# A change to a kernel

A Trainium2 kernel in raw Bass. Each change is traced through the code before it is run; then its result is given, and at the end why.

## The inputs

From the reference program:

~~~python
D_MODEL = 1024
BATCH = 1
SEQ = 512
DEPTH = 2
HEAD_DIM = 64
BLOCK = 128
SWA_HEADS = D_MODEL // (2 * HEAD_DIM)
SWA_KV_HEADS = SWA_HEADS // 4
SWA_GROUP = SWA_HEADS // SWA_KV_HEADS
WINDOW = 128
RWKV_HEADS = D_MODEL // (2 * HEAD_DIM)
RWKV_DIM = RWKV_HEADS * HEAD_DIM
DECAY_LORA = 64
ICLR_LORA = 64
GATE_LORA = 128
FOX_HEADS = D_MODEL // HEAD_DIM
FOX_DIM = FOX_HEADS * HEAD_DIM
D_FF = 2816
PLE_DIM = 256
N_EVEN = (DEPTH + 1) // 2
N_ODD = DEPTH // 2
NORM_EPS = 1e-6
GN_EPS = 64e-5
L2_EPS = 1e-12
SWA_Q = SWA_HEADS * HEAD_DIM
SWA_KV = SWA_KV_HEADS * HEAD_DIM
SWA_COLS = SWA_Q + 2 * SWA_KV
RWKV_COLS = 3 * RWKV_DIM + DECAY_LORA + ICLR_LORA + GATE_LORA
RWKV_SPLITS = [RWKV_DIM, 2 * RWKV_DIM, 3 * RWKV_DIM,
               3 * RWKV_DIM + DECAY_LORA, 3 * RWKV_DIM + DECAY_LORA + ICLR_LORA]
EVEN_IN = SWA_COLS + RWKV_COLS
EVEN_OUT = SWA_Q + RWKV_DIM
FOX_IN = 3 * FOX_DIM + FOX_HEADS
kernel_name = "hybrid_swa_rwkv7_fox_macaron"
~~~

The reference program's inputs, by name, type and shape:

~~~text
x: float32 [1, 512, 1024]
p: float32 [2, 1, 512, 256]
ffn1_norm: float32 [2, 1024]
ffn1_w_gu: float32 [2, 1024, 5632]
ffn1_w_down: float32 [2, 2816, 1024]
mix_norm: float32 [2, 1024]
ffn2_norm: float32 [2, 1024]
ffn2_w_gu: float32 [2, 1024, 5632]
ffn2_w_down: float32 [2, 2816, 1024]
ple_norm: float32 [2, 1024]
ple_w_gate: float32 [2, 1024, 1024]
ple_w_proj: float32 [2, 256, 1024]
even_w_in: float32 [1, 1024, 2560]
even_w_out: float32 [1, 1024, 1024]
swa_sinks: float32 [1, 8]
rwkv_mu: float32 [1, 1792]
rwkv_w0: float32 [1, 512]
rwkv_w2: float32 [1, 64, 512]
rwkv_a0: float32 [1, 512]
rwkv_a2: float32 [1, 64, 512]
rwkv_g2: float32 [1, 128, 512]
rwkv_k_k: float32 [1, 512]
rwkv_k_a: float32 [1, 512]
rwkv_r_k: float32 [1, 8, 64]
rwkv_ln_w: float32 [1, 512]
rwkv_ln_b: float32 [1, 512]
fox_w_in: float32 [1, 1024, 3088]
fox_b_f: float32 [1, 16]
fox_w_out: float32 [1, 1024, 1024]
final_norm: float32 [1024]
~~~

## The kernel

This version passes the check below. Parts that the changes do not touch are left out, as marked.

~~~python
import math
from contextlib import ExitStack
import concourse.bass as bass
from concourse import mybir
F32 = mybir.dt.float32
F32R = mybir.dt.float32r
ALU = mybir.AluOpType
ACT = mybir.ActivationFunctionType
AX = mybir.AxisListType
P = 128
T = 512
DM = 1024
DT = DM // P
# ... lines 14 to 16 left out
PLE = 256
FOX_HEADS = 16
# ... lines 19 to 27 left out
NB = T // P
MASKED = 1e30
PT = PLE // P
HD = 64
# ... lines 32 to 60 left out
class Jobs:
    FIRST = 2
    def __init__(self):
        self.tiles = []
        self.phases = {}
    def phase(self, name, tiles):
        self.phases[name] = (len(self.tiles) + self.FIRST, len(tiles))
        self.tiles += tiles
    def of(self, n):
        n -= self.FIRST
        return self.tiles[n] if n < len(self.tiles) else 0
def trunk(nc, dram, out, stages=STAGES):
    ctx = ExitStack()
    with ctx:
        def sb(name, shape, dt=F32, stack=ctx):
            return stack.enter_context(nc.sbuf_tensor(name, shape, dt))
        def sem(name):
            return ctx.enter_context(nc.semaphore(name))
        jobs = Jobs()
        norms = {}
        stage_base = {}
        for st in stages:
            stage_base[st] = len(jobs.tiles) + jobs.FIRST
            norms[st] = len(norms)
# ... lines 85 to 89 left out
            elif st.startswith("ple"):
                jobs.phase(st, [DT + PT] * DT)
# ... lines 92 to 97 left out
        norms["final"] = len(norms)
        mixers = {st: k for k, st in enumerate(s for s in stages if s[:3] in ("fox", "eve"))}
# ... lines 100 to 102 left out
        for st in stages:
# ... lines 104 to 106 left out
        ple_index = {st: k for k, st in enumerate(s for s in stages if s.startswith("ple"))}
        gain_of = {"ffn1": "ffn1_norm", "ffn2": "ffn2_norm", "ple": "ple_norm", "even": "mix_norm",
                   "fox": "mix_norm"}
        vectors = [dram[gain_of[st[:-2]]][int(st[-1])] for st in stages] + [dram["final_norm"]]
        rwkv = {}
        if "even_0" in stages:
            for name in ("mu", "w0", "a0", "k_k", "k_a", "r_k", "ln_w", "ln_b"):
                v = dram["rwkv_" + name][0]
                rwkv[name] = sum(u.shape[0] for u in vectors) // P
                vectors.append(v.rearrange("h d -> (h d)") if name == "r_k" else v)
        VECS = sum(v.shape[0] for v in vectors) // P
        x = sb("x", [P, DT, T])
        vec_rows = sb("vec_rows", [VECS, P])
        vecs = sb("vecs", [P, VECS])
        gains = vecs[:, 0:len(norms) * DT].rearrange("p (n d) -> p n d", d=DT)
# ... lines 122 to 127 stand in the diff
        def view(name, shape, dt=F32):
            with ExitStack() as s:
                if offset[0]:
                    s.enter_context(nc.sbuf_tensor("ahead_of_" + name, [P, offset[0] // 4], F32))
                t = s.enter_context(nc.sbuf_tensor(name, shape, dt))
            offset[0] += -(-4 * math.prod(shape[1:]) // 32) * 32
# ... lines 134 to 136 left out
        act_in, act_out, other, prod, sq, sq_sum, rms, rinv = [
            view(name, [P, T]) for name in "act_in act_out other prod sq sq_sum rms rinv".split()]
        at(W)
        w_raw = [view(f"w_raw{s}", [P, 2 * DT, P]) for s in range(2)]
        w_hi = [view(f"w_hi{s}", [P, 2 * DT, P], F32R) for s in range(2)]
        w_lo = [view(f"w_lo{s}", [P, 2 * DT, P], F32R) for s in range(2)]
# ... lines 143 to 150 left out
        emb_hi = view("emb_hi", [P, PT, T], F32R)
        emb_lo = view("emb_lo", [P, PT, T], F32R)
# ... lines 153 to 156 left out
        rows_in = view("rows_in", [P, T // P, DM])
        rows_out = view("rows_out", [P, T // P, DM])
        scaled = view("scaled", [P, DT, T])
# ... lines 160 to 230 left out
        tmp = [[act_in, act_out, other, prod, sq, sq_sum, rms, rinv], []]
# ... lines 232 to 239 left out
            we.append(view(f"we{q}", [P, 2, NC, C]))
        cum_dram = nc.dram_tensor("cum_dram", [FOX_HEADS, T], F32, kind="Internal").ap()
        bank = [ctx.enter_context(nc.psum_tensor(f"bank{b}", [P, T], F32)) for b in range(8)]
        consts_ready = sem("consts_ready")
        rows_loaded = [sem(f"rows_loaded{b}") for b in range(T // P)]
# ... lines 245 to 250 stand in the diff
        job_done = sem("job_done")
        banks_free = sem("banks_free")
        x_ready = sem("x_ready")
        xn_hi_ready = sem("xn_hi_ready")
        xn_ready = sem("xn_ready")
        sq_ready = sem("sq_ready")
        sq_sum_ready = sem("sq_sum_ready")
        ms_ready = sem("ms_ready")
        rms_ready = sem("rms_ready")
# ... lines 260 to 265 left out
        xt_ready = sem("xt_ready")
        scaled_ready = sem("scaled_ready")
        ot_ready = sem("ot_ready")
        ot_by_vector = sem("ot_by_vector")
        ot_by_scalar = sem("ot_by_scalar")
# ... lines 271 to 274 left out
        emb_ready = sem("emb_ready")
# ... lines 276 to 306 left out
        def each_job(e, name, step, peel_first=False):
            base, count = jobs.phases[name]
            lead = 2 if peel_first else 0
            for j in range(lead):
                step(base + j, j, (base + j) % 2, jobs.of(base + j + 2))
            if count - 2 > lead:
                with e.Fori(0, (count - 2 - lead) // 2) as i:
                    for s in range(2):
                        step(i * 2 + (base + lead + s), i * 2 + (lead + s), (base + lead + s) % 2,
                             jobs.of(base + lead + s + 2))
            for j in range(count - 2, count):
                step(base + j, j, (base + j) % 2, jobs.of(base + j + 2))
        def loads_due(n, slot):
            return 32 * (n // 2) if isinstance(n, int) else n * 16 - 16 * slot
        def load_tiles(e, n, slot, first, tiles, src):
            e.dma_start(w_raw[slot][:, first:first + tiles], src).then_inc(w_loaded[slot], 16)
        def split_hi(act, n, slot, tiles):
            if tiles:
                act.wait_ge(w_loaded[slot], loads_due(n, slot))
                nc.scalar.copy(w_hi[slot][:, 0:tiles], w_raw[slot][:, 0:tiles]).then_inc(w_hi_ready, 1)
        def split_lo(dve, n, slot, tiles):
            if tiles:
                dve.wait_ge(w_hi_ready, n + 1)
                nc.vector.tensor_tensor(w_lo[slot][:, 0:tiles], w_raw[slot][:, 0:tiles],
                                        w_hi[slot][:, 0:tiles].bitcast(F32),
                                        ALU.subtract).then_inc(w_ready, 1)
        def product(dst, slot, first, tiles, hi, lo, before=None):
            for k in range(tiles):
                if before is not None:
                    before(k)
                w = (w_hi[slot][:, first + k], w_lo[slot][:, first + k])
                nc.tensor.matmul(dst, w[0], hi[:, k], start=k == 0, stop=False)
                nc.tensor.matmul(dst, w[1], hi[:, k], start=False, stop=False)
                last = nc.tensor.matmul(dst, w[0], lo[:, k], start=False, stop=k == tiles - 1)
            return last
        def gain_hi(act, norm, d):
            if norm == norms["final"]:
                act.wait_ge(x_ready, d + (DT * norm + 1))
# ... lines 345 to 351 stand in the diff
            if norm == norms["final"]:
                return
            dve.wait_ge(xn_hi_ready, d + (DT * norm + 1))
            nc.vector.scalar_tensor_tensor(xn_lo[:, ds(d)], x[:, ds(d)], gains[:, norm, ds(d)],
                                           xn_hi[:, ds(d)].bitcast(F32), ALU.mult,
                                           ALU.subtract).then_inc(xn_ready, 1)
        def square_sum(pool, norm):
            pool.wait_ge(x_ready, DT * norm + 1)
# ... lines 360 to 370 stand in the diff
            if norm:
                pe.wait_ge(rms_ready, norm)
            nc.tensor.matmul(bank[4][:], ones[:], sq_sum[:], start=True, stop=True).then_inc(ms_ready, 1)
        def root(act, norm):
            act.wait_ge(ms_ready, norm + 1)
            if norm:
                act.wait_ge(rinv_ready, norm)
            nc.scalar.activation(rms[:], bank[4][:], ACT.Sqrt, bias=eps_col[:],
                                 scale=1.0 / DM).then_inc(rms_ready, 1)
        def inverse(dve, norm):
            dve.wait_ge(rms_ready, norm + 1)
            nc.vector.reciprocal(rinv[:], rms[:]).then_inc(rinv_ready, 1)
        def ffn_load(e, st, w_gu, w_down):
            gu = w_gu.rearrange("(k p) f -> p k f", p=P)
            f0 = 0
            for half, tiles in enumerate(HALVES):
                def up(n, j, slot, _):
                    e.wait_ge(w_ready, n - 1)
# ... lines 389 to 391 left out
                each_job(e, f"{st}up{half}", up)
                down_rows = w_down[f0 * P:(f0 + tiles) * P].rearrange("(k p) f -> p k f", p=P)
                def down(n, j, slot, _):
                    e.wait_ge(w_ready, n - 1)
                    for k in (0, tiles // 2):
                        load_tiles(e, n, slot, k, tiles // 2,
                                   down_rows[:, k:k + tiles // 2, ds(j * P, P)])
                each_job(e, f"{st}down{half}", down)
                f0 += tiles
        def ffn_tensor(pe, st):
            norm = norms[st]
            h0 = h_base[st]
# ... lines 404 to 415 stand in the diff
                    first = isinstance(j, int) and j == 0
                    pe.wait_ge(w_ready, n + 1)
                    pe.wait_ge(banks_free, n - 1)
                    product(bank[2 * slot][:], slot, 0, tiles, h_hi, h_lo,
                            (lambda k: pe.wait_ge(h_ready, h0 + k + 1)) if first else None
                            ).then_inc(job_done, 1)
                each_job(pe, f"{st}down{half}", down, peel_first=True)
                h0 += tiles
# ... lines 424 to 429 stand in the diff
                    act.wait_ge(job_done, n + 1)
                    split_hi(act, n + 2, slot, ahead)
                    act.wait_ge(act_in_ready, j + (g0 + 1))
                    nc.scalar.activation(act_out[:], act_in[:], ACT.Silu).then_inc(act_out_ready, 1)
                    act.wait_ge(prod_ready, j + (h0 + 1))
                    nc.scalar.copy(h_hi[:, ds(j)], prod[:]).then_inc(h_hi_ready, 1)
                each_job(act, f"{st}up{half}", up)
                g0 += tiles
                h0 += tiles
                def down(n, j, slot, ahead):
                    if half:
                        gain_hi(act, norm + 1, j)
                    act.wait_ge(job_done, n + 1)
                    split_hi(act, n + 2, slot, ahead)
                each_job(act, f"{st}down{half}", down)
# ... lines 445 to 450 stand in the diff
                def up(n, j, slot, ahead):
                    dve.wait_ge(job_done, n + 1)
                    nc.vector.tensor_tensor(act_in[:], bank[2 * slot][:], rinv[:],
                                            ALU.mult).then_inc(act_in_ready, 1)
                    nc.vector.tensor_tensor(other[:], bank[2 * slot + 1][:], rinv[:],
                                            ALU.mult).then_inc(banks_free, 1)
                    split_lo(dve, n + 2, slot, ahead)
                    dve.wait_ge(act_out_ready, j + (g0 + 1))
                    dve.wait_ge(banks_free, n + 1)
# ... lines 460 to 462 left out
                    nc.vector.tensor_tensor(h_lo[:, ds(j)], prod[:], h_hi[:, ds(j)].bitcast(F32),
                                            ALU.subtract).then_inc(h_ready, 1)
                each_job(dve, f"{st}up{half}", up)
                g0 += tiles
                h0 += tiles
                def down(n, j, slot, ahead):
                    dve.wait_ge(job_done, n + 1)
                    step = nc.vector.scalar_tensor_tensor(x[:, ds(j)], bank[2 * slot][:], 0.5,
                                                          x[:, ds(j)], ALU.mult, ALU.add)
                    if half:
                        step.then_inc(x_ready, 1)
                        dve.wait_ge(x_ready, j + (DT * (norm + 1) + 1))
                        dve.sem_inc(banks_free, 1)
                        gain_lo(dve, norm + 1, j)
                    else:
                        step.then_inc(banks_free, 1)
                    split_lo(dve, n + 2, slot, ahead)
                each_job(dve, f"{st}down{half}", down)
        def ple_load_rows(e, st, p):
            e.wait_ge(job_done, stage_base[stages[norms[st] - 1]])
            e.dma_start(emb_rows[:], p.rearrange("(b p) c -> p b c", p=P)).then_inc(emb_loaded, 16)
        def ple_load(e, st, w_gate, w_proj):
            gate = w_gate.rearrange("(k p) c -> p k c", p=P)
            proj = w_proj.rearrange("(k p) c -> p k c", p=P)
            def job(n, j, slot, _):
                e.wait_ge(w_ready, n - 1)
                load_tiles(e, n, slot, 0, DT, gate[:, :, ds(j * P, P)])
                load_tiles(e, n, slot, DT, PT, proj[:, :, ds(j * P, P)])
            each_job(e, st, job)
        def ple_tensor(pe, st):
            norm, m = norms[st], ple_index[st]
            def job(n, j, slot, _):
                first = isinstance(j, int) and j == 0
                pe.wait_ge(w_ready, n + 1)
                pe.wait_ge(banks_free, n - 1)
                product(bank[2 * slot][:], slot, 0, DT, xn_hi, xn_lo,
                        (lambda k: pe.wait_ge(xn_ready, DT * norm + k + 1)) if first else None)
                if first:
                    mean_square(pe, norm)
                    pe.wait_ge(emb_loaded, 16 * (m + 1))
                    for k in range(PT):
                        for b in range(T // P):
                            last = nc.tensor.transpose(bank[5 + k][:, b * P:(b + 1) * P],
                                                       emb_rows[:, b, k * P:(k + 1) * P], ident[:])
                        last.then_inc(emb_t_ready, 1)
                    pe.wait_ge(emb_ready, PT * (m + 1))
                product(bank[2 * slot + 1][:], slot, DT, PT, emb_hi, emb_lo).then_inc(job_done, 1)
            each_job(pe, st, job, peel_first=True)
        def ple_scalar(act, st):
            norm, m = norms[st], ple_index[st]
            for k in range(PT):
                act.wait_ge(emb_t_ready, PT * m + k + 1)
                nc.scalar.copy(emb_hi[:, k], bank[5 + k][:]).then_inc(emb_hi_ready, 1)
            root(act, norm)
            def job(n, j, slot, ahead):
                act.wait_ge(job_done, n + 1)
                split_hi(act, n + 2, slot, ahead)
                act.wait_ge(act_in_ready, j + (gated_base[st] + 1))
                nc.scalar.activation(act_out[:], act_in[:], ACT.Sigmoid).then_inc(act_out_ready, 1)
                if norm + 1 == norms["final"]:
                    gain_hi(act, norm + 1, j)
            each_job(act, st, job)
            if norm + 1 < norms["final"]:
                with act.Fori(0, DT) as d:
                    gain_hi(act, norm + 1, d)
        def ple_vector(dve, st):
            norm, m = norms[st], ple_index[st]
            for k in range(PT):
                dve.wait_ge(emb_hi_ready, PT * m + k + 1)
                nc.vector.tensor_tensor(emb_lo[:, k], bank[5 + k][:], emb_hi[:, k].bitcast(F32),
                                        ALU.subtract).then_inc(emb_ready, 1)
            inverse(dve, norm)
            dve.wait_ge(rinv_ready, norm + 1)
            def job(n, j, slot, ahead):
                dve.wait_ge(job_done, n + 1)
                nc.vector.tensor_tensor(act_in[:], bank[2 * slot][:], rinv[:],
                                        ALU.mult).then_inc(act_in_ready, 1)
                split_lo(dve, n + 2, slot, ahead)
                dve.wait_ge(act_out_ready, j + (gated_base[st] + 1))
                nc.vector.tensor_tensor(prod[:], act_out[:], bank[2 * slot + 1][:],
                                        ALU.mult).then_inc(banks_free, 1)
                dve.wait_ge(banks_free, n + 1)
                nc.vector.tensor_tensor(x[:, ds(j)], x[:, ds(j)], prod[:], ALU.add).then_inc(x_ready, 1)
            each_job(dve, st, job)
            if norm + 1 < norms["final"]:
                with dve.Fori(0, DT) as d:
                    gain_lo(dve, norm + 1, d)
        def out_load(e, st, w_out):
            rows = w_out.rearrange("(k p) c -> p k c", p=P)
            def job(n, j, slot, _):
                e.wait_ge(w_ready, n - 1)
# ... lines 554 to 556 left out
        def out_tensor(pe, st):
            y0 = DT * mixers[st]
            def job(n, j, slot, _):
                first = isinstance(j, int) and j == 0
                pe.wait_ge(w_ready, n + 1)
                pe.wait_ge(banks_free, n - 1)
                product(bank[2 * slot][:], slot, 0, DT, y_hi, y_lo,
                        (lambda k: pe.wait_ge(y_ready, y0 + k + 1)) if first else None
                        ).then_inc(job_done, 1)
            each_job(pe, st + "out", job, peel_first=True)
        def out_scalar(act, st):
            def job(n, j, slot, ahead):
                gain_hi(act, norms[st] + 1, j)
                act.wait_ge(job_done, n + 1)
                split_hi(act, n + 2, slot, ahead)
            each_job(act, st + "out", job)
        def out_vector(dve, st):
            norm = norms[st] + 1
            def job(n, j, slot, ahead):
                dve.wait_ge(job_done, n + 1)
                nc.vector.tensor_tensor(x[:, ds(j)], bank[2 * slot][:], x[:, ds(j)],
                                        ALU.add).then_inc(x_ready, 1)
                dve.wait_ge(x_ready, j + (DT * norm + 1))
                dve.sem_inc(banks_free, 1)
# ... lines 581 to 589 left out
        def even_load(e, st, w_in):
# ... lines 591 to 593 left out
            for j, pair in enumerate(pairs):
                e.wait_ge(w_ready, base + j - 1)
                for part, col in enumerate(pair):
                    load_tiles(e, base + j, (base + j) % 2, part * DT, DT, cols[:, :, col:col + P])
            for m in range(2):
                n = base + 2 + m
                e.wait_ge(w_ready, n - 1)
                for part in range(2):
                    load_tiles(e, n, n % 2, part * DT, DT, cols[:, :, (2 * m + part) * P:][:, :, 0:P])
            with e.Fori(0, 3 * RP // 4) as i:
                for j in range(2):
                    n = i * 2 + (base + 4 + j)
                    e.wait_ge(w_ready, n - 1)
# ... lines 607 to 609 left out
        def even_tensor(pe, st):
            norm = norms[st]
            base = jobs.phases[st + "in"][0]
            def groups(first, last):
                for g in range(first, last):
                    n = base + g // (2 * DT)
                    slot, k, t = n % 2, g % DT, g % (2 * DT)
                    if t == 0:
                        pe.wait_ge(w_ready, n + 1)
                        pe.wait_ge(banks_free, n - 1)
# ... lines 620 to 628 left out
            def logits(a, u):
                if u == 0:
                    pe.wait_ge(banks_free, base + 2 + a // 2 + 1)
# ... lines 632 to 694 left out
        def even_scalar(act, st):
# ... lines 696 to 701 left out
            def exponents(a):
                for h in range(2):
# ... lines 704 to 706 left out
                    for n in range(NB):
                        nc.scalar.activation(swa_p[:, h, n], swa_logit[:, h, n], ACT.Exp,
                                             bias=swa_nm[:, h, n:n + 1], accum_out=swa_sum[:, h, n:n + 1])
                    nc.scalar.activation(swa_esink[:, h], swa_nm[:, h], ACT.Exp,
                                         bias=swa_sink[:, 2 * a + h:2 * a + h + 1]
# ... lines 712 to 718 left out
            def values_hi(a):
                act.wait_ge(E["swa_o_done"], a + 1)
                nc.scalar.copy(y_hi[:, a], bank[6][:]).then_inc(y_hi_ready, 1)
# ... lines 722 to 741 left out
        def even_vector(dve, st):
# ... lines 743 to 756 left out
            dve.sem_inc(banks_free, 1)
# ... lines 758 to 761 left out
            nc.vector.tensor_tensor(lora_in[:, 1, 1:T + 1], bank[2 * slot + 1][:], rinv[:],
                                    ALU.mult).then_inc(banks_free, 1)
            split_lo(dve, base + 3, slot, jobs.of(base + 3))
            dve.wait_ge(banks_free, base + 2)
            dve.wait_ge(E["lora_zeroed"], 1)
            for t, (diff, mixed) in enumerate(((prod, act_in), (act_out, other))):
                nc.vector.tensor_tensor(diff[:], lora_in[:, t, 0:T], lora_in[:, t, 1:T + 1],
                                        ALU.subtract).then_inc(E["lora_step"], 1)
# ... lines 770 to 820 left out
            def values_lo(a):
                dve.wait_ge(y_hi_ready, y0 + a + 1)
                nc.vector.tensor_tensor(y_lo[:, a], bank[6][:], y_hi[:, a].bitcast(F32),
                                        ALU.subtract).then_inc(y_ready, 1)
            def step(k):
# ... lines 826 to 837 left out
                mm.then_inc(banks_free, 1)
# ... lines 839 to 854 left out
        def even_pool(pool, st):
# ... lines 856 to 886 left out
            def shift(k):
                pool.wait_ge(banks_free, base + 2 + k + 1)
                if k >= 4:
                    pool.wait_ge(E["hb_mixed"], 2 * (k - 3))
                for t in range(2):
                    i = 2 * (k - 2) + t
                    nc.gpsimd.tensor_tensor(hb_diff[k % 2][t][:], hb[:, i, 0:T], hb[:, i, 1:T + 1],
                                            ALU.subtract).then_inc(E["hb_diff"], 1)
# ... lines 895 to 1070 left out
        def rwkv_scalar(act, st):
            def copy(dst, src, name, scale=1.0):
                nc.scalar.activation(dst, src, ACT.Copy, scale=scale).then_inc(step(name), 1)
            for h in range(2):
# ... lines 1075 to 1078 left out
                for q in range(2):
                    due(act, "lora", h, q)
                    nc.scalar.activation(tmp[q][0][:], rb(q, 0)[:], ACT.Sigmoid, bias=vec("w0", h, q))
                    nc.scalar.activation(tmp[q][1][:], rb(q, 1)[:], ACT.Sigmoid,
                                         bias=vec("a0", h, q)).then_inc(step("sigmoids"), 1)
# ... lines 1084 to 1127 left out
                for q in range(2):
                    due(act, "gn_summed", h, q)
                    nc.scalar.activation(gn_dev[:, q], gn_sum[:, q], ACT.Sqrt, bias=gn_eps[:],
                                         scale=1.0 / HD).then_inc(step("gn_std"), 1)
                for q in range(2):
                    due(act, "y_done", h, q)
                    nc.scalar.copy(y_hi[:, 2 * h + RP + q], tmp[q][6][:]).then_inc(y_hi_ready, 1)
        def rwkv_vector(dve, st):
# ... lines 1136 to 1149 left out
            for h in range(2):
# ... lines 1151 to 1160 left out
                for q in range(2):
                    nc.vector.tensor_scalar(bk[:, q, 1], tmp[q][1][:], 1.0, vec("k_a", h, q),
                                            ALU.subtract, ALU.mult).then_inc(step("ka"), 1)
# ... lines 1164 to 1231 left out
                for q in range(2):
                    due(dve, "gq", h, q)
                    due(dve, "diag", h, q)
                    for odd, src in split(q, 3, 0):
                        def of(ap):
                            return ap.rearrange("p w (c t) -> p c w t", t=C)[:, odd::2]
# ... lines 1238 to 1280 left out
        def rwkv_constants(pool):
# ... lines 1282 to 1287 left out
            def select(m, op, base, pattern, channel):
                for hh in range(2):
                    half = m[hh * HD:(hh + 1) * HD]
# ... lines 1291 to 1354 left out
        def fox_load(e, st, w_in):
            base = jobs.phases[st + "in"][0]
            cols = w_in.rearrange("(k p) c -> p k c", p=P)
            e.wait_ge(w_ready, base - 1)
# ... lines 1359 to 1363 left out
            with e.Fori(0, PAIRS) as i:
                n = i * 2 + (base + 1)
                slot = (base + 1) % 2
                e.wait_ge(w_ready, n - 1)
                for part in range(2):
                    load_tiles(e, n, slot, part * DT, DT, cols[:, :, ds(i * P + part * DM, P)])
                e.wait_ge(w_ready, n)
# ... lines 1371 to 1373 left out
        def fox_tensor(pe, st):
# ... lines 1375 to 1377 left out
            pe.wait_ge(w_ready, base + 1)
            pe.wait_ge(banks_free, base - 1)
# ... lines 1380 to 1382 left out
            def iteration(i, project, attend, multiply):
# ... lines 1384 to 1386 left out
                def groups(first, last):
                    if not project:
                        return
                    for g in range(first, last):
                        job, k = g // (2 * DT), g % DT
                        sl = slot if job == 0 else 1 - slot
                        if g == 0 or g == 2 * DT:
                            pe.wait_ge(w_ready, n + job + 1)
                            pe.wait_ge(banks_free, n + job - 1)
# ... lines 1396 to 1403 left out
                def logits(u):
                    if not attend:
                        return
                    if u == 0:
                        pe.wait_ge(banks_free, n - 1)
# ... lines 1409 to 1498 left out
        def fox_scalar(act, st):
# ... lines 1500 to 1507 left out
            nc.scalar.activation(prod[0:FOX_HEADS], act_out[0:FOX_HEADS], ACT.Ln,
                                 bias=ones[0:FOX_HEADS, 0:1]).then_inc(z_log_ready, 1)
            act.wait_ge(job_done, base + 1)
            split_hi(act, base + 2, slot, jobs.of(base + 2))
            def values_hi(a):
                act.wait_ge(o_done, a + 1)
                nc.scalar.copy(y_hi[:, ds(a)], bank[6][:]).then_inc(y_hi_ready, 1)
            def iteration(i, project, attend, multiply, ahead_a, ahead_b):
# ... lines 1516 to 1518 left out
                def exponent(u):
# ... lines 1520 to 1523 left out
                    for h in range(2):
                        act.wait_ge(max_ready, a * (2 * NB) + (2 * u + h + 1))
                        nc.scalar.activation(fox_logit[:, h, at:at + cols], fox_logit[:, h, at:at + cols],
                                             ACT.Exp, bias=fox_nmax[:, qb, h:h + 1],
                                             accum_out=fox_sum[:, qb, h:h + 1]).then_inc(exp_ready, 1)
# ... lines 1529 to 1570 left out
        def fox_vector(dve, st):
# ... lines 1572 to 1579 left out
            nc.vector.tensor_tensor(act_in[g], bank[2 * slot][g, :], rinv[g], ALU.mult).then_inc(banks_free, 1)
            dve.wait_ge(banks_free, base + 1)
# ... lines 1582 to 1587 left out
            nc.vector.scalar_tensor_tensor(rms[g], act_in[g], 0.0, prod[g], ALU.min,
                                           ALU.subtract).then_inc(log_f_ready, 1)
# ... lines 1590 to 1592 left out
            nc.vector.tensor_tensor_scan(fox_cum[:], act_out[g], rms[g], 0.0, ALU.mult,
                                         ALU.add).then_inc(cum_ready, 1)
            split_lo(dve, base + 2, slot, jobs.of(base + 2))
            def values_lo(a):
                dve.wait_ge(y_hi_ready, a + (y0 + 1))
                nc.vector.tensor_tensor(y_lo[:, ds(a)], bank[6][:], y_hi[:, ds(a)].bitcast(F32),
                                        ALU.subtract).then_inc(y_ready, 1)
            def iteration(i, project, attend, multiply, ahead_a, ahead_b):
# ... lines 1601 to 1603 left out
                def logits(u):
# ... lines 1605 to 1612 left out
                    for h in range(2):
                        if qb:
                            nc.vector.scalar_tensor_tensor(
                                fox_logit[:, h, at:at + qb * P], bank[4 + h][:, 0:qb * P], cq[h],
                                fox_c[:, h, 0:qb * P], ALU.add, ALU.subtract)
                        nc.vector.scalar_tensor_tensor(
                            fox_logit[:, h, at + qb * P:at + cols], bank[4 + h][:, qb * P:cols], cq[h],
                            fox_cm[:, h, qb], ALU.add, ALU.subtract).then_inc(logit_ready, 1)
# ... lines 1621 to 1630 left out
                if not (isinstance(i, int) and i == 0):
                    dve.wait_ge(job_done, n)
                    nc.vector.tensor_tensor(fox_v[:], bank[2 * (1 - slot_a)][:], rinv[:],
                                            ALU.mult).then_inc(v_ready, 1)
                    dve.wait_ge(v_ready, i)
                    dve.sem_inc(banks_free, 1)
                    split_lo(dve, n + 1, 1 - slot_a, ahead_b)
# ... lines 1638 to 1647 left out
                if project:
                    dve.wait_ge(job_done, n + 1)
                    nc.vector.scalar_tensor_tensor(fox_q[:], bank[2 * slot_a][:], HD ** -0.5, rinv[:],
                                                   ALU.mult, ALU.mult)
                    nc.vector.tensor_tensor(fox_k[:], bank[2 * slot_a + 1][:], rinv[:],
                                            ALU.mult).then_inc(banks_free, 1)
                    split_lo(dve, n + 2, slot_a, ahead_a)
            A, B = 2 * DT, DT
            out0, out1 = jobs.of(base + 1 + 2 * PAIRS), jobs.of(base + 2 + 2 * PAIRS)
# ... lines 1657 to 1662 left out
            with dve.Fori(2, PAIRS - 1) as i:
# ... lines 1664 to 1667 left out
        def fox_pool(pool, st):
# ... lines 1669 to 1693 left out
                    for h in range(2):
                        nc.gpsimd.tensor_tensor(
                            fox_logit[:, h, at:at + cols], fox_logit[:, h, at:at + cols],
                            fox_rcp[:, NB - 1 - u, h:h + 1].broadcast_to([P, cols]), ALU.mult
                        ).then_inc(p_ready, 1)
            pair(0, False)
# ... lines 1700 to 1707 stand in the diff
        @block.sync
        def _(sp):
            for b in range(T // P):
                sp.dma_start(rows_in[:, b], dram["x"][0, b * P:(b + 1) * P, :]).then_inc(rows_loaded[b], 16)
            for st in stages:
                layer = int(st[-1])
                if st.startswith("ffn"):
                    ffn_load(sp, st, dram[st[:4] + "_w_gu"][layer], dram[st[:4] + "_w_down"][layer])
                elif st.startswith("ple"):
                    ple_load(sp, st, dram["ple_w_gate"][layer], dram["ple_w_proj"][layer])
                elif st.startswith("even"):
                    even_load(sp, st, dram["even_w_in"][0])
                    out_load(sp, st, dram["even_w_out"][0])
# ... lines 1721 to 1729 stand in the diff
        @block.gpsimd
        def _(pool):
            nc.gpsimd.memset(ones[:], 1.0).then_inc(consts_ready, 1)
            nc.gpsimd.memset(eps_col[:], EPS).then_inc(consts_ready, 1)
# ... lines 1734 to 1743 stand in the diff
                elif st.startswith("fox"):
                    fox_pool(pool, st)
            square_sum(pool, final)
        @block.tensor
# ... lines 1748 to 1766 stand in the diff
                elif st.startswith("ple"):
                    ple_tensor(pe, st)
                elif st.startswith("even"):
                    even_tensor(pe, st)
                    rwkv_tensor(pe, st)
                    out_tensor(pe, st)
# ... lines 1773 to 1811 stand in the diff
                elif st.startswith("ple"):
                    ple_scalar(act, st)
                elif st.startswith("even"):
                    even_scalar(act, st)
                    rwkv_scalar(act, st)
                    out_scalar(act, st)
# ... lines 1818 to 1849 stand in the diff
                elif st.startswith("ple"):
                    ple_vector(dve, st)
                elif st.startswith("even"):
                    even_vector(dve, st)
                    rwkv_vector(dve, st)
                    out_vector(dve, st)
                elif st.startswith("fox"):
                    fox_vector(dve, st)
                    out_vector(dve, st)
            dve.wait_ge(rms_ready, final + 1)
            nc.vector.reciprocal(rinv[:, 0:NB], rms[:, 0:NB]).then_inc(rinv_ready, 1)
            dve.wait_ge(rinv_ready, final + 1)
            for q in range(0, 2 * NB, 2):
                dve.wait_ge(ot_ready, q + 1)
                nc.vector.tensor_scalar(out_rows(q), out_bank(q)[:], rinv[:, q % NB:q % NB + 1], None,
                                        ALU.mult).then_inc(ot_by_vector, 1)
def kernel(**inputs):
    import numpy as _np
    import concourse.bacc as _bacc
    from concourse import mybir as _mybir
    from concourse.bass_utils import run_bass_kernel_spmd as _run
    nc = _bacc.Bacc("TRN2", target_bir_lowering=False, num_devices=1)
    arrays, dram = {}, {}
    for name, a in inputs.items():
        arrays[f"in_{name}_dram"] = a = _np.ascontiguousarray(a)
        dram[name] = nc.dram_tensor(f"in_{name}_dram", a.shape, _mybir.dt.from_np(a.dtype),
# ... lines 1876 to 1880 left out
~~~

## The check

Each version is built for the chip and then run in the instruction-level simulator with its race detector on. The run must end, and the outputs must be finite and agree with the reference within bounds. A version can fail by a data race, a semaphore race, a deadlock, NaN or inf, wrong values, a read of memory that it has not written, or a refusal by the build. The simulator fills memory that was never written with NaN and refuses most reads of bytes that still belong to an earlier tile.

## Change 1, to the kernel above

~~~diff
--- before.py
+++ after.py
@@ -122,6 +122,7 @@
         ident = sb("ident", [P, P])
         ones = sb("ones", [P, P])
         eps_col = sb("eps_col", [P, 1])
+        row_ss = sb("row_ss", [P, T // P])
         offset = [0]
         def at(kib):
             offset[0] = int(kib * 1024)
@@ -245,6 +246,15 @@
         vecs_t_ready = sem("vecs_t_ready")
         vecs_ready = sem("vecs_ready")
         vecs_loaded = sem("vecs_loaded")
+        first_gain_loaded = sem("first_gain_loaded")
+        first_gain_t_ready = sem("first_gain_t_ready")
+        first_gain_ready = sem("first_gain_ready")
+        row_squared = sem("row_squared")
+        x_by_vector = sem("x_by_vector")
+        x_by_scalar = sem("x_by_scalar")
+        w_first_half = sem("w_first_half")
+        w_second_half = sem("w_second_half")
+        last_squared = sem("last_squared")
         w_loaded = [sem(f"w_loaded{s}") for s in range(2)]
         w_hi_ready = sem("w_hi_ready")
         w_ready = sem("w_ready")
@@ -345,7 +355,8 @@
                 nc.scalar.activation(scaled[:, ds(d)], x[:, ds(d)], ACT.Copy,
                                      scale=gains[:, norm, ds(d)]).then_inc(scaled_ready, 1)
                 return
-            act.wait_ge(x_ready, d + (DT * norm + 1))
+            if norm:
+                act.wait_ge(x_ready, d + (DT * norm + 1))
             nc.scalar.activation(xn_hi[:, ds(d)], x[:, ds(d)], ACT.Copy,
                                  scale=gains[:, norm, ds(d)]).then_inc(xn_hi_ready, 1)
         def gain_lo(dve, norm, d):
@@ -360,11 +371,11 @@
             if norm:
                 pool.wait_ge(ms_ready, norm)
             nc.gpsimd.tensor_tensor(sq_sum[:], x[:, 0], x[:, 0], ALU.mult).then_inc(sq_sum_ready, 1)
-            with pool.Fori(1, DT) as d:
+            with pool.Fori(1, DT - 1 if norm == norms["final"] else DT) as d:
                 pool.wait_ge(x_ready, d + (DT * norm + 1))
                 pool.wait_ge(sq_sum_ready, d + DT * norm)
                 nc.gpsimd.tensor_tensor(sq[:], x[:, ds(d)], x[:, ds(d)], ALU.mult).then_inc(sq_ready, 1)
-                pool.wait_ge(sq_ready, d + (DT - 1) * norm)
+                pool.wait_ge(sq_ready, d + (DT - 1) * (norm - 1))
                 nc.gpsimd.tensor_tensor(sq_sum[:], sq_sum[:], sq[:], ALU.add).then_inc(sq_sum_ready, 1)
         def mean_square(pe, norm):
             pe.wait_ge(sq_sum_ready, DT * (norm + 1))
@@ -404,12 +415,22 @@
             for half, tiles in enumerate(HALVES):
                 def up(n, j, slot, _):
                     first = half == 0 and isinstance(j, int) and j == 0
-                    pe.wait_ge(w_ready, n + 1)
-                    pe.wait_ge(banks_free, n - 1)
+                    if first and norm == 0:
+                        pe.wait_ge(w_first_half, 1)
+                        pe.wait_ge(x_by_vector, 1)
+                        pe.wait_ge(x_by_scalar, 1)
+                    else:
+                        pe.wait_ge(w_ready, n + 1)
+                        pe.wait_ge(banks_free, n - 1)
                     product(bank[2 * slot][:], slot, 0, DT, xn_hi, xn_lo,
                             (lambda k: pe.wait_ge(xn_ready, DT * norm + k + 1)) if first else None)
                     if first:
                         mean_square(pe, norm)
+                    if first and norm == 0:
+                        pe.wait_ge(vecs_loaded, 16 * (len(vectors) - 1))
+                        nc.tensor.transpose(bank[5][:, 0:VECS], vec_rows[:], ident[0:VECS, 0:VECS]
+                                            ).then_inc(vecs_t_ready, 1)
+                        pe.wait_ge(w_ready, n + 1)
                     product(bank[2 * slot + 1][:], slot, DT, DT, xn_hi, xn_lo).then_inc(job_done, 1)
                 each_job(pe, f"{st}up{half}", up, peel_first=half == 0)
                 def down(n, j, slot, _):
@@ -424,6 +445,8 @@
         def ffn_scalar(act, st):
             norm = norms[st]
             root(act, norm)
+            if norm == 0:
+                act.wait_ge(vecs_ready, 1)
             h0, g0 = h_base[st], gated_base[st]
             for half, tiles in enumerate(HALVES):
                 def up(n, j, slot, ahead):
@@ -445,6 +468,9 @@
         def ffn_vector(dve, st):
             norm = norms[st]
             inverse(dve, norm)
+            if norm == 0:
+                dve.wait_ge(vecs_t_ready, 1)
+                nc.vector.tensor_copy(vecs[:, DT:VECS], bank[5][:, DT:VECS]).then_inc(vecs_ready, 1)
             dve.wait_ge(rinv_ready, norm + 1)
             h0, g0 = h_base[st], gated_base[st]
             for half, tiles in enumerate(HALVES):
@@ -1700,8 +1726,9 @@
             with pool.Fori(1, PAIRS) as a:
                 pair(a, True)
         final = norms["final"]
+        out_order = [q for q in range(2 * NB) if q != NB - 1] + [NB - 1]
         def out_bank(q):
-            return bank[(5, 6, 7, 0, 1, 2, 3, 5)[q]]
+            return bank[(4, 5, 6, 7, 0, 1, 2, 3)[q]]
         def out_rows(q):
             return rows_out[:, q % NB, q // NB * T:(q // NB + 1) * T]
         first_jobs = range(jobs.FIRST, jobs.FIRST + 2)
@@ -1721,9 +1748,9 @@
                 elif st.startswith("fox"):
                     fox_load(sp, st, dram["fox_w_in"][0])
                     out_load(sp, st, dram["fox_w_out"][0])
-            for q in range(2 * NB):
+            for i, q in enumerate(out_order):
                 half, b = divmod(q, NB)
-                sp.wait_ge(ot_by_scalar if q % 2 else ot_by_vector, q // 2 + 1)
+                sp.wait_ge(ot_by_scalar if i % 2 else ot_by_vector, i // 2 + 1)
                 sp.dma_start(out[0, b * P:(b + 1) * P, half * T:(half + 1) * T], out_rows(q)
                              ).then_inc(out_stored, 16)
             sp.wait_ge(out_stored, 16 * 2 * NB)
@@ -1734,10 +1761,22 @@
             pool.wait_ge(consts_ready, 1)
             nc.gpsimd.affine_select(out=ident[:], in_=ones[:], compare_op=ALU.is_equal, fill=0.0, base=0,
                                     pattern=[[-1, P]], channel_multiplier=1).then_inc(consts_ready, 1)
+            row = 0
+            for i, v in enumerate(vectors):
+                if i:
+                    pool.dma_start(vec_rows[row:row + v.shape[0] // P, :],
+                                   v.rearrange("(d p) -> d p", p=P)).then_inc(vecs_loaded, 16)
+                row += v.shape[0] // P
+            for n in first_jobs:
+                pool.wait_ge(w_hi_ready, n + 1)
+                nc.gpsimd.tensor_tensor(w_lo[n % 2][:, DT:2 * DT], w_raw[n % 2][:, DT:2 * DT],
+                                        w_hi[n % 2][:, DT:2 * DT].bitcast(F32), ALU.subtract
+                                        ).then_inc(w_second_half, 1)
             for st in stages:
                 if st.startswith("ple"):
                     ple_load_rows(pool, st, dram["p"][int(st[-1]), 0])
-                square_sum(pool, norms[st])
+                if norms[st]:
+                    square_sum(pool, norms[st])
                 if st.startswith("even"):
                     even_pool(pool, st)
                     rwkv_pool(pool, st)
@@ -1748,19 +1787,18 @@
         def _(pe):
             pe.sem_inc(job_done, jobs.FIRST)
             pe.wait_ge(consts_ready, 3)
-            for d in range(DT):
-                if d == 4:
-                    pe.wait_ge(vecs_loaded, 16 * len(vectors))
-                    nc.tensor.transpose(bank[0][:, 0:VECS], vec_rows[:], ident[0:VECS, 0:VECS]
-                                        ).then_inc(vecs_t_ready, 1)
-                if d >= 4:
-                    pe.wait_ge(x_ready, d - 3)
-                for b in range(T // P):
-                    if d == 0:
-                        pe.wait_ge(rows_loaded[b], 16)
-                    last = nc.tensor.transpose(bank[4 + d % 4][:, b * P:(b + 1) * P],
+            pe.wait_ge(first_gain_loaded, 16)
+            nc.tensor.transpose(bank[7][:, 0:DT], vec_rows[0:DT], ident[0:DT, 0:DT]
+                                ).then_inc(first_gain_t_ready, 1)
+            for b in range(T // P):
+                pe.wait_ge(rows_loaded[b], 16)
+                for d in range(DT):
+                    if b == 0 and d == 7:
+                        pe.wait_ge(first_gain_ready, 1)
+                    last = nc.tensor.transpose(bank[d][:, b * P:(b + 1) * P],
                                                rows_in[:, b, d * P:(d + 1) * P], ident[:])
-                last.then_inc(xt_ready, 1)
+                    if b == T // P - 1:
+                        last.then_inc(xt_ready, 1)
             for st in stages:
                 if st.startswith("ffn"):
                     ffn_tensor(pe, st)
@@ -1773,39 +1811,52 @@
                 elif st.startswith("fox"):
                     fox_tensor(pe, st)
                     out_tensor(pe, st)
-            for q in range(2 * NB):
+            def turn_rows(q):
                 half, b = divmod(q, NB)
-                if q == 3:
-                    pe.wait_ge(sq_sum_ready, DT * (final + 1))
-                    pe.wait_ge(rms_ready, final)
-                    for k in range(NB):
-                        mm = nc.tensor.matmul(bank[4][:, k:k + 1], sq_sum[:, k * P:(k + 1) * P],
-                                              ones[:, 0:1], start=True, stop=True)
-                    mm.then_inc(ms_ready, 1)
-                    pe.wait_ge(banks_free, jobs.FIRST + len(jobs.tiles))
-                if q == 7:
-                    pe.wait_ge(ot_by_vector, 1)
                 for k in range(4):
-                    d = 4 * half + k
-                    if b == 0:
-                        pe.wait_ge(scaled_ready, d + 1)
                     last = nc.tensor.transpose(out_bank(q)[:, k * P:(k + 1) * P],
-                                               scaled[:, d, b * P:(b + 1) * P], ident[:])
+                                               scaled[:, 4 * half + k, b * P:(b + 1) * P], ident[:])
                 last.then_inc(ot_ready, 1)
+            pe.wait_ge(sq_sum_ready, DT * final + DT - 1)
+            pe.wait_ge(emb_ready, PT * 2)
+            for b in range(NB):
+                nc.tensor.matmul(bank[7][:, b:b + 1], sq_sum[:, b * P:(b + 1) * P], ones[:, 0:1],
+                                 start=b == 0, stop=False)
+            pe.wait_ge(rms_ready, final)
+            pe.wait_ge(scaled_ready, DT // 2)
+            for q in range(NB - 1):
+                turn_rows(q)
+            pe.wait_ge(last_squared, 1)
+            for b in range(NB):
+                mm = nc.tensor.matmul(bank[7][:, b:b + 1], sq[:, b * P:(b + 1) * P], ones[:, 0:1],
+                                      start=False, stop=b == NB - 1)
+            mm.then_inc(ms_ready, 1)
+            pe.wait_ge(banks_free, jobs.FIRST + len(jobs.tiles))
+            pe.wait_ge(scaled_ready, DT)
+            for q in range(NB, 2 * NB):
+                turn_rows(q)
+            pe.wait_ge(rms_ready, final + 1)
+            turn_rows(NB - 1)
         @block.scalar
         def _(act):
-            row = 0
-            for v in vectors:
-                act.dma_start(vec_rows[row:row + v.shape[0] // P, :],
-                              v.rearrange("(d p) -> d p", p=P)).then_inc(vecs_loaded, 16)
-                row += v.shape[0] // P
+            act.dma_start(vec_rows[0:DT, :], vectors[0].rearrange("(d p) -> d p", p=P)
+                          ).then_inc(first_gain_loaded, 16)
             act.sem_inc(w_hi_ready, jobs.FIRST)
-            act.wait_ge(vecs_ready, 1)
-            for d in range(DT):
-                if d in (1, 4):
-                    n = first_jobs[d // 4]
-                    split_hi(act, n, n % 2, jobs.of(n))
+            for b in range(T // P):
+                act.wait_ge(rows_loaded[b], 16)
+                nc.scalar.activation(rows_out[:, b], rows_in[:, b], ACT.Square, accum_out=row_ss[:, b:b + 1]
+                                     ).then_inc(row_squared, 1)
+            act.wait_ge(first_gain_ready, 1)
+            for d in range(1, DT, 2):
+                act.wait_ge(xt_ready, d + 1)
+                nc.scalar.copy(x[:, d], bank[d][:]).then_inc(x_by_scalar, 1)
+                act.wait_ge(x_by_vector, d // 2 + 1)
+                gain_hi(act, 0, d - 1)
+                if d == 1:
+                    split_hi(act, first_jobs[0], first_jobs[0] % 2, jobs.of(first_jobs[0]))
+                act.wait_ge(x_by_scalar, d // 2 + 1)
                 gain_hi(act, 0, d)
+            split_hi(act, first_jobs[1], first_jobs[1] % 2, jobs.of(first_jobs[1]))
             for st in stages:
                 if st.startswith("ffn"):
                     ffn_scalar(act, st)
@@ -1818,32 +1869,58 @@
                 elif st.startswith("fox"):
                     fox_scalar(act, st)
                     out_scalar(act, st)
+            act.wait_ge(sq_sum_ready, DT * final + DT - 1)
+            nc.scalar.activation(sq[:], x[:, DT - 1], ACT.Square).then_inc(last_squared, 1)
             act.wait_ge(ms_ready, final + 1)
             act.wait_ge(rinv_ready, final)
-            nc.scalar.activation(rms[:, 0:NB], bank[4][:, 0:NB], ACT.Sqrt, bias=eps_col[:],
+            nc.scalar.activation(rms[:, 0:NB], bank[7][:, 0:NB], ACT.Sqrt, bias=eps_col[:],
                                  scale=1.0 / DM).then_inc(rms_ready, 1)
             act.wait_ge(rinv_ready, final + 1)
-            for q in range(1, 2 * NB, 2):
-                act.wait_ge(ot_ready, q + 1)
-                nc.scalar.activation(out_rows(q), out_bank(q)[:], ACT.Copy, scale=rinv[:, q % NB:q % NB + 1]
-                                     ).then_inc(ot_by_scalar, 1)
+            for i, q in enumerate(out_order):
+                if i % 2:
+                    act.wait_ge(ot_ready, i + 1)
+                    nc.scalar.activation(out_rows(q), out_bank(q)[:], ACT.Copy,
+                                         scale=rinv[:, q % NB:q % NB + 1]).then_inc(ot_by_scalar, 1)
         @block.vector
         def _(dve):
             dve.sem_inc(w_ready, jobs.FIRST)
             dve.sem_inc(banks_free, jobs.FIRST)
-            for d in range(DT + 3):
-                if d < DT:
-                    dve.wait_ge(xt_ready, d + 1)
-                    nc.vector.tensor_copy(x[:, d], bank[4 + d % 4][:]).then_inc(x_ready, 1)
-                if d == 3:
-                    dve.wait_ge(vecs_t_ready, 1)
-                    nc.vector.tensor_copy(vecs[:], bank[0][:, 0:VECS]).then_inc(vecs_ready, 1)
-                    dve.wait_ge(vecs_ready, 1)
-                if d >= 3:
-                    gain_lo(dve, 0, d - 3)
-                if d in (4, 8):
-                    n = first_jobs[d // 8]
-                    split_lo(dve, n, n % 2, jobs.of(n))
+            def split_first_half(n):
+                dve.wait_ge(w_hi_ready, n + 1)
+                nc.vector.tensor_tensor(w_lo[n % 2][:, 0:DT], w_raw[n % 2][:, 0:DT],
+                                        w_hi[n % 2][:, 0:DT].bitcast(F32), ALU.subtract
+                                        ).then_inc(w_first_half, 1)
+            def from_rows(d):
+                dve.wait_ge(xt_ready, d + 1)
+                nc.vector.tensor_copy(x[:, d], bank[d][:]).then_inc(x_by_vector, 1)
+            dve.wait_ge(consts_ready, 3)
+            dve.wait_ge(first_gain_t_ready, 1)
+            nc.vector.tensor_copy(vecs[:, 0:DT], bank[7][:, 0:DT]).then_inc(first_gain_ready, 1)
+            for b in range(T // P):
+                dve.wait_ge(row_squared, b + 1)
+                nc.vector.tensor_scalar(sq_sum[:, b * P:(b + 1) * P], ident[:], row_ss[:, b:b + 1], None,
+                                        ALU.mult).then_inc(sq_sum_ready, DT // (T // P))
+            from_rows(0)
+            from_rows(2)
+            dve.wait_ge(first_gain_ready, 1)
+            dve.wait_ge(x_by_vector, 1)
+            gain_lo(dve, 0, 0)
+            from_rows(4)
+            split_first_half(first_jobs[0])
+            from_rows(6)
+            for d in range(1, DT):
+                if d % 2:
+                    dve.wait_ge(x_by_scalar, d // 2 + 1)
+                else:
+                    dve.wait_ge(x_by_vector, d // 2 + 1)
+                gain_lo(dve, 0, d)
+            dve.sem_inc(x_ready, DT)
+            for k, n in enumerate(first_jobs):
+                if k:
+                    split_first_half(n)
+                dve.wait_ge(w_first_half, k + 1)
+                dve.wait_ge(w_second_half, k + 1)
+                dve.sem_inc(w_ready, 1)
             for st in stages:
                 if st.startswith("ffn"):
                     ffn_vector(dve, st)
~~~

### Trace

1. Hunks in order.
 - New buffer `row_ss` [P,4].
 - Nine new semaphores.
 - `gain_hi` skips the `x_ready` wait at norm 0.
 - `square_sum` runs `Fori(1, DT - 1)` for the final norm and uses base `(DT-1)*(norm-1)` for `sq_ready`.
 - `ffn_tensor` gets norm 0 waits on halves of w, and transposes `vec_rows` into bank 5.
 - `ffn_scalar` waits `vecs_ready`; `ffn_vector` copies `vecs[:, DT:VECS]`.
 - `out_order` is added, and `out_bank` becomes (4,5,6,7,0,1,2,3).
 - The sync stores follow `out_order`.
 - gpsimd loads the later vectors, splits the second halves and skips `square_sum` at norm 0.
 - Tensor prologue: banks 0..7, gain in bank 7. Tensor epilogue: `turn_rows`, bank 7 sums.
 - Scalar prologue: Square with `accum_out` into `rows_out` and `row_ss`. Scalar epilogue: `sq` for tile 7, output loop over `out_order`.
 - Vector prologue rewritten. The last hunk stops at `ffn_vector(dve, st)`, so the vector output loop is not in the diff.

2. Prologue banks. The first gain goes to `bank[7][:, 0:DT]`. DVE copies it out with `first_gain_ready`, and PE waits for that at `b == 0 and d == 7`. Banks 0..6 have no earlier reader. `xt_ready` is incremented only in the b=3 pass, so value d+1 means that all four column blocks of bank d are written. DVE drains 0,2,4,6 and Act drains 1,3,5,7, each bank by one engine. PE writes bank d no more after that increment, until job 2.

3. Does job 2 reuse a bank too soon? Bank 0 waits `x_by_vector` 1 and bank 1 waits `x_by_scalar` 1. `mean_square` writes bank 4 after `xn_ready` 8. DVE's `gain_lo(4)` stood behind `x_by_vector` 3, so bank 4 is drained. The transpose into bank 5 is covered likewise, by `x_by_scalar` 3 ahead of `gain_lo(5)`. Job 3 on banks 2 and 3 comes later still.

4. Mean square at norm 0. `sq_sum[:, b*P+j] = ident * row_ss[:, b]`, so the product with ones gives `row_ss[j, b]` on every partition, the row's sum of squares. Increments are 4 × `DT // (T // P)` = 4 × 2 = 8, which meets `sq_sum_ready` 8. Each block waits `row_squared` b+1. `ident` is covered by `consts_ready` 3.

5. Pool counts. For norm 1, `sq_ready` starts at 0 and waits d + 7*0, which is right because norm 0 adds none. The final norm has d = 1..6 and adds 1+6 = 7 to `sq_sum_ready`, so PE and Act both wait for `DT * final + 7`. These counts agree.

6. Does the start block itself? SP needs `w_ready` 1 and gets 2 at once. Act splits job 2 at d=1, giving `w_hi_ready` 3. DVE and Pool then split the halves, and DVE adds to `w_ready` after `w_first_half` 1 and `w_second_half` 1. Act's `vecs_ready` wait follows `root`. DVE's copy needs `rms_ready` 1, already given by `root`, and `vecs_t_ready`, which PE gives before its wait on `w_ready`. There is no cycle.

7. `x_ready`: DVE adds 8 after waiting `x_by_scalar` 4 and `x_by_vector` 4, so norm 1 waits on 9 as before. Is a norm 0 read of x by Act open against DVE's later write? `gain_lo` waited `xn_hi_ready` for each d, which closes it. The gain columns `vecs[:, 0:DT]` are written before `first_gain_ready`. The rest is written before `vecs_ready`, which Act waits for before norm 1.

8. `rows_out` is now written at the start. Its place in the layout stands partly in left-out lines (`at(...)`), so overlap with other views cannot be settled here.

9. Final sums. The first matmul, `start=b == 0`, clears bank 7's bits. Columns 1..3 then find clear bits and overwrite. The second pass with `start=False` adds. This is the idiom of the Trainium skill's PSUM page: the start flag only on the first matmul in the bank, with disjoint columns. `turn_rows` for q = 0,1,2 uses banks 4,5,6. Bank 4 is guarded by `rms_ready` final, banks 5 and 6 by `emb_ready`. `turn_rows(3)` into bank 7 waits `rms_ready` final+1. Act's write of `sq` follows the last pool add through `sq_sum_ready`; x tile 7 was already waited for in `gain_hi`.

10. Output order. With NB=4, `out_order` = [0,1,2,4,5,6,7,3]. PE issues exactly that: q 0,1,2, then 4,5,6,7, then 3, so `ot_ready` i+1 belongs to `out_order[i]`. Act takes odd i: i=1 is q=1, i=3 is q=4, i=5 is q=6, i=7 is q=3. The store at odd i waits `ot_by_scalar` i//2+1, consistent with Act. Even i, which is q = 0,2,5,7, waits `ot_by_vector`.

11. Does the vector engine produce q = 0,2,5,7? Its loop is printed outside the diff and keeps `for q in range(0, 2 * NB, 2):` with `dve.wait_ge(ot_ready, q + 1)` and `out_rows(q)`. It takes q = 0,2,4,6.
 - q=0 waits 1 and q=2 waits 3: both right.
 - q=4 waits 5. Bank 0 is ready at 4, and Act also processes q=4 after `ot_ready` 4.
 - q=6 waits 7. Act processes q=6 after 6.
 - q=5 and q=7 are handled by nobody.

12. Ordering of the doubled work. For q=4 Act reads bank 0 and writes `rows_out[:, 0, 512:1024]`; DVE reads the same bank and writes the same bytes. Act waits only on `ot_ready` and the earlier `rinv_ready`, and DVE only on `ot_ready` and `rinv_ready`. Neither waits on `ot_by_vector` or `ot_by_scalar`, so nothing orders the two writes. The PSUM page also counts two engines reading one bank at once as a collision. In addition, SP stores q=4 after `ot_by_scalar` 2, with no wait that covers DVE's write of q=4, so the DMA reads bytes that DVE may be writing. The same holds for q=6 with bank 2.

13. Values. The store of q=5 goes after `ot_by_vector` 3, which DVE's q=4 raises. It therefore sends whatever stood in `rows_out[:, 1, 512:1024]`: the early squares, or bytes of a view laid over them. q=7 is alike. Those output blocks are wrong on every schedule.

14. Weighing. The prologue and the sums close. The fault is the vector output loop left on the old numbering. The unordered writes by Act and DVE of `out_rows(4)` and `out_rows(6)`, with shared reads of banks 0 and 2, exist on every schedule and would be met by the race detector during the run. The wrong values of q=5 and q=7 come after that. The forecast is a data race, with wrong values as the second possibility.

Verdict before the run: it fails with a data race (chance of passing: 2 in 100).

### Result

The version failed with a data race.

~~~text
PsumBankConflict: PSUM bank conflict (core 0): DVE READ(bank0) and the earlier Activation READ(bank0) both use PSUM bank 0, partitions 0-31, and nothing orders them: the earlier instruction is Activation instruction #794 and engine DVE is only synchronized with Activation instructions through #792.
Prior Instruction I-11602 : ACT Activation wait:S[ot_ready]>=4 out=[dt.float32@rows_out_set+512:[[4096, 128], [1, 512]]] in=[dt.float32@bank0_set:[[512, 128], [1, 512]], 0, dt.float32@rinv_set:[[512, 128], [1, 1]], 0] func=ActivationFunctionType.Copy  update:S[ot_by_scalar]++1
Current Instruction I-14173 : DVE TensorScalarPtr wait:S[ot_ready]>=5 out=[dt.float32@rows_out_set+512:[[4096, 128], [1, 512]]] in=[dt.float32@bank0_set:[[512, 128], [1, 512]], dt.float32@rinv_set:[[512, 128], [1, 1]]] op0=AluOpType.mult reverse0=False op1=AluOpType.bypass reverse1=False apply_transpose=False is_tensor_scalar_addr=False is_scalar_tensor_tensor=False is_tensor_tensor_scan=False negate_second_output=False  update:S[ot_by_vector]++1
~~~

## Trying a fix

Steps 11 and 12 found this fault. `ot_ready` >= 4 is the scalar engine's wait (#794) for i = 3, q = 4; `ot_ready` >= 5 is the vector loop's for its old q = 4. Both read bank 0 and write `rows_out` at +512.

~~~diff
--- before.py
+++ after.py
@@ -1937,6 +1937,7 @@
             nc.vector.reciprocal(rinv[:, 0:NB], rms[:, 0:NB]).then_inc(rinv_ready, 1)
             dve.wait_ge(rinv_ready, final + 1)
-            for q in range(0, 2 * NB, 2):
-                dve.wait_ge(ot_ready, q + 1)
+            for i in range(0, 2 * NB, 2):
+                q = out_order[i]
+                dve.wait_ge(ot_ready, i + 1)
                 nc.vector.tensor_scalar(out_rows(q), out_bank(q)[:], rinv[:, q % NB:q % NB + 1], None,
                                         ALU.mult).then_inc(ot_by_vector, 1)
~~~

The vector loop now takes q = 0, 2, 5, 7 at `ot_ready` 1, 3, 5, 7, so it shares no bank or output block with the scalar engine, and each store's `ot_by_vector` count belongs to its own block. Four increments remain four. The remaining risk is a wrong value that the race hid, in the split sums of bank 7 or the new prologue; their counts agree, so a pass is likely. Chance of passing: 93 in 100.

The patched version passed the check.

The run bears out the cause and the forecast: four increments on `ot_by_vector` still serve four stores, and no second fault showed. The patched version was not run on a chip. The patch cures the fault by giving DVE the items that Act leaves, with no added wait and no part of the change taken back. The scalar loop, the tensor order and the stores already follow `out_order`, so no other printed place needs mending.

## Why change 1 failed

The deciding rule is that two engines on one PSUM bank and quadrant must be ordered, reads included. It comes from the Trainium skill's PSUM page. Before the change Act took q = 1,3,5,7, and the one bank that both engines read in their output loops, 5, was protected by `pe.wait_ge(ot_by_vector, 1)` before q=7. 

On a chip the unpatched output would be wrong as well: the stores of q=5 and q=7 send blocks that no engine computed, on any schedule, and overlapping reads can raise `PSUM_COLLISION` with wrong data (not run).

The trace in hindsight. The forecast was right, and steps 11 and 12 decided it. Step 8 left open whether `rows_out` overlaps other views, since that rests on left-out `at(...)` lines. The failing run got past the start block to the output loops and reported no conflict there, and the patched version's pass shows no harm from that placement in the simulator. Step 13's wrong blocks, q=5 and q=7, were not reached by the failing run's comparison; the patched version computes both. The second unordered pair, at q=6 on bank 2, follows from the code and is gone there too.

To carry over. When a change renumbers work that several engines share by a common order or parity, list for every engine, including loops outside the diff, which items it takes and which semaphore value it waits for. Then check that each item is done exactly once and that no two engines read or write one PSUM bank and quadrant without something that orders them.
